# A change to a kernel

A Trainium2 kernel in raw Bass. Each change is traced through the code before it is run; then its result is given, and at the end why.

## The inputs

From the reference program:

~~~python
D_MODEL = 1024
BATCH = 1
SEQ = 1024
DEPTH = 1
CHUNK = 64
NORM_EPS = 1e-6
HG_HEADS = 4
HG_DK = 128
HG_DV = 128
HG_KEY = HG_HEADS * HG_DK
HG_VAL = HG_HEADS * HG_DV
GLA_HEADS = 4
GLA_DK = 64
GLA_DV = 128
GLA_KEY = GLA_HEADS * GLA_DK
GLA_VAL = GLA_HEADS * GLA_DV
GLA_RANK = 16
GLA_TAU = 16.0
ML_HEADS = 4
ML_DK = 64
ML_DV = 128
ML_KEY = ML_HEADS * ML_DK
ML_VAL = ML_HEADS * ML_DV
CONV_K = 4
D_MIX = HG_VAL + GLA_VAL + ML_VAL
SEGMENTS = (
    ("hg_q", HG_KEY), ("hg_f", HG_KEY), ("hg_i", HG_VAL), ("hg_z", HG_VAL),
    ("gla_q", GLA_KEY), ("gla_k", GLA_KEY), ("gla_v", GLA_VAL), ("gla_a", GLA_RANK), ("gla_z", GLA_VAL),
    ("ml_q", ML_KEY), ("ml_k", ML_KEY), ("ml_v", ML_VAL), ("ml_i", ML_HEADS), ("ml_f", ML_HEADS),
    ("ml_o", ML_VAL), ("ml_z", ML_VAL),
)
N_IN = (3 * HG_KEY + HG_VAL) - HG_KEY + HG_VAL + (2 * GLA_KEY + 2 * GLA_VAL + GLA_RANK) + (2 * ML_KEY + 3 * ML_VAL + 2 * ML_HEADS)
_first_inputs = first_inputs
RET_HEADS = 4
def setup_inputs(seed=0):
    out = dict(first_inputs(seed))
    for name, value in second_inputs(seed + 1).items():
        if name != "x":
            out[name + "_2"] = value
    for name, value in third_inputs(seed + 2).items():
        if name != "x":
            out[name + "_3"] = value
    return out
def setup_inputs(seed=0):
    import zlib
    import numpy as np
    out = dict(_drawn_inputs(seed))
    spreads = {}
    factors = {}
    for name, (base, spread) in spreads.items():
        noise = np.random.default_rng([zlib.crc32(name.encode()), seed]).standard_normal(out[name].shape)
        drawn = base * np.exp(spread * noise) if base else spread * noise
        out[name] = jnp.asarray(drawn.astype(out[name].dtype))
    for name, factor in factors.items():
        out[name] = (out[name] * factor).astype(out[name].dtype)
    return out
~~~

## The kernel

This version passes the check below. Parts that the changes do not touch are left out, as marked.

~~~python
from contextlib import ExitStack
import numpy as np
import concourse.bass as bass
from concourse import mybir
from concourse.alu_op_type import AluOpType as ALU
ACT = mybir.ActivationFunctionType
F32 = mybir.dt.float32
U32 = mybir.dt.uint32
P = 128
T = 1024
D = 1024
KD = D // P
C = 128
NCH = T // C
# ... lines 15 to 17 left out
def segments(sizes):
    at, out = 0, {}
# ... lines 20 to 35 left out
def per_chunk(mat):
    return mat.unsqueeze(1).to_broadcast([P, NCH, C])
def bits(mask):
    return per_chunk(mask.bitcast(U32))
def chunks(ap, n=NCH):
    return ap.rearrange("p (c t) -> p c t", c=n)
class Stage:
# ... lines 43 to 54 left out
    def sb(self, name, shape, dt=F32):
        return self.ctx.enter_context(self.nc.sbuf_tensor(f"{self.name}_{name}", shape, dt))
# ... lines 57 to 60 left out
        block = self.ctx.enter_context(self.nc.Block())
        @block.gpsimd
        def _(pool):
            for s in Stage.ended:
                pool.sem_clear(s)
# ... lines 66 to 85 left out
def load_tiles(sp, core, st, wt, slots, loaded, proj_done, first, ntile, units):
    for t in range(ntile):
        sp.dma_start(slots[:, t, :], wt[(first + t) * P:(first + t + 1) * P, :]).then_inc(loaded[t], 16)
    if units > 1:
        with sp.Fori(1, units) as u:
            for t in range(ntile):
                at = sp.snap(u * (ntile * P) + (first + t) * P)
                sp.wait_ge(proj_done, u * ntile + (t + 1 - ntile))
                sp.dma_start(slots[:, t, :], wt[bass.ds(at, P), :]).then_inc(loaded[t], 16)
def load_input(core, x_dram):
    nc = core.nc
    with Stage(nc, "ldx") as st:
        xin = st.sb("xin", [P, 2, D])
        loaded = [st.sem("x_loaded0"), st.sem("x_loaded1")]
        turned, kept = st.sem("turned"), st.sem("kept")
        block = st.block()
        @block.sync
        def _(sp):
            for c in range(NCH):
                if c >= 2:
                    sp.wait_ge(turned, c - 1)
                sp.dma_start(xin[:, c % 2, :], x_dram[c * P:(c + 1) * P, :]).then_inc(loaded[c % 2], 16)
# ... lines 108 to 118 left out
        def _(dve):
            for c in range(NCH):
                dve.wait_ge(turned, c + 1)
                dve.tensor_copy(core.xT[:, :, c * C:(c + 1) * C], chunks(pair(core, c % 2))).then_inc(kept, 1)
def rms_norm(core, name, src, gain, dst, eps=NORM_EPS):
# ... lines 124 to 127 left out
        block = st.block()
        @block.scalar
        def _(act):
            for k in range(KD):
                if k >= 2:
                    act.wait_ge(summed, k - 1)
                act.activation(sq[:, k % 2, :], src[:, k, :], ACT.Square).then_inc(squared, 1)
            act.wait_ge(summed, KD)
            act.activation(rstd[:, :], pair(core, 0), ACT.Sqrt, bias=core.const(eps)).then_inc(rooted, 1)
        @block.tensor
        def _(pe):
            for k in range(KD):
                pe.wait_ge(squared, k + 1)
                for half in range(2):
                    ins = pe.matmul(pair(core, 0)[:, half * 512:half * 512 + 512], core.mean_d[:, :],
                                    sq[:, k % 2, half * 512:half * 512 + 512],
                                    start=(k == 0), stop=(k == KD - 1))
                ins.then_inc(summed, 1)
        @block.vector
        def _(dve):
            dve.wait_ge(rooted, 1)
            step = Chain(dve, normed)
            step(dve.reciprocal(rstd[:, :], rstd[:, :]))
            for k in range(KD):
                dve.scalar_tensor_tensor(dst[:, k, :], src[:, k, :], core.col(gain, k), rstd[:, :],
                                         ALU.mult, ALU.mult)
def out_projection(core, name, y, nk, wt, dst, gate=None):
# ... lines 155 to 158 left out
        block = st.block()
        @block.sync
        def _(sp):
            for s in range(2):
                sp.dma_start(w[:, s, :], wt[s * P:(s + 1) * P, :]).then_inc(loaded[s], 16)
            with sp.Fori(1, KD // 2) as i:
                for s in range(2):
                    sp.wait_ge(done, 2 * i + (s - 1))
                    sp.dma_start(w[:, s, :], wt[bass.ds(i * (2 * P) + s * P, P), :]).then_inc(loaded[s], 16)
        @block.tensor
        def _(pe):
            with pe.Fori(0, KD // 2) as i:
                for s in range(2):
                    pe.wait_ge(loaded[s], 16 * i + 16)
                    pe.wait_ge(added, 2 * i + (s + 1))
                    project_features(pe, pair(core, s), w[:, s, :], y, nk=nk).then_inc(done, 1)
        @block.vector
        def _(dve):
            dve.sem_inc(added, 2)
            with dve.Fori(0, KD // 2) as i:
                for s in range(2):
                    dve.wait_ge(done, 2 * i + (s + 1))
                    o = dst[:, bass.ds(2 * i + s, 1), :].rearrange("p a t -> p (a t)")
                    dve.tensor_tensor(o, pair(core, s), o, ALU.add).then_inc(added, 1)
def store_output(core, src, out_dram):
    with Stage(core.nc, "out") as st:
        rows = st.sb("rows", [P, 2, D])
        stored = [st.sem("stored0"), st.sem("stored1")]
        turned, copied = st.sem("turned"), st.sem("copied")
        block = st.block()
        @block.tensor
        def _(pe):
            for c in range(NCH):
                if c >= 2:
                    pe.wait_ge(copied, c - 1)
                for k in range(KD):
                    ins = pe.transpose(pair(core, c % 2)[:, k * P:(k + 1) * P],
                                       src[:, k, c * C:(c + 1) * C], core.ident[:, :])
                ins.then_inc(turned, 1)
        @block.vector
        def _(dve):
            for c in range(NCH):
                dve.wait_ge(turned, c + 1)
                if c >= 2:
                    dve.wait_ge(stored[c % 2], 16 * (c // 2))
                dve.tensor_copy(rows[:, c % 2, :], pair(core, c % 2)).then_inc(copied, 1)
        @block.sync
        def _(sp):
            for c in range(NCH):
                sp.wait_ge(copied, c + 1)
                sp.dma_start(out_dram[c * P:(c + 1) * P, :], rows[:, c % 2, :]).then_inc(stored[c % 2], 16)
            for s in range(2):
                sp.wait_ge(stored[s], 16 * (NCH // 2))
LEVELS = 7
def level_views(ap, lvl):
    v = ap.rearrange("p (n two m) -> p n two m", two=2, m=1 << lvl)
    return v[:, :, 0, :], v[:, :, 1, :]
# ... lines 216 to 226 left out
        block = st.block()
        @block.sync
        def _(sp):
            sp.dma_start(w[:, :], wt[tile * P:(tile + 1) * P, :]).then_inc(w_loaded, 16)
            sp.dma_start(wa2[:, :], w_a2).then_inc(a2_loaded, 16)
# ... lines 232 to 268 left out
        e, one = st.sb("e", [P, 4]), st.sb("one", [P, 4])
        dve_step, exped, shifted = st.sem("dve_step"), st.sem("exped"), st.sem("shifted")
        block = st.block()
# ... lines 272 to 275 left out
        def _(dve):
            step = Chain(dve, dve_step)
            dve.tensor_tensor(e[:, :], logits, logits, ALU.subtract).then_inc(shifted, 1)
            dve.wait_ge(exped, 1)
            step(dve.reciprocal(one[:, :], e[:, :]))
            step(dve.tensor_tensor(e[:, :], e[:, :], one[:, :], ALU.mult))
            step(dve.tensor_tensor(lb, e[:, :], e[:, :], ALU.subtract))
            step(dve.tensor_scalar(om, lb, -1.0, 1.0, ALU.mult, ALU.add))
        @block.scalar
        def _(act):
            act.wait_ge(shifted, 1)
            act.activation(e[:, :], e[:, :], ACT.Exp).then_inc(exped, 1)
def vector_decay_branch(core, name, nsub, units, wt, first, col_q, col_k, col_z, brow, wcol, y, gl=None):
# ... lines 289 to 292 left out
    with Stage(core.nc, name) as st:
# ... lines 294 to 302 left out
        S = {n: st.sem(n) for n in (
            "proj_done", "evacuated", "unit_free", "qk_ready", "gate_ready", "log_ready", "expo_ready", "expd",
            "factors", "level_done", "att_kept", "keys_turned", "keys_kept", "update_done", "state_ready",
            "out_done", "squared", "mean_done", "rooted", "dve_step", "passed")}
        A, B = [pair(core, 0), pair(core, 1)], [pair(core, 2), pair(core, 3)]
        Bflat = core.ps[:, 4 * 512:8 * 512]
        def rows(sub):
            return slice(sub * 64, sub * 64 + 64) if nsub == 2 else slice(0, P)
        block = st.block()
        @block.sync
        def _(sp):
            load_tiles(sp, core, st, wt, w, loaded, S["proj_done"], first, nt, units)
# ... lines 315 to 408 left out
        def _(dve):
            per = (2 if hg else 1) + (NCH - 3) + 1 + 3 * nsub - 1
# ... lines 411 to 486 left out
def ml_gates(core, wt, tile, rows_dram, cols):
    H = 4
# ... lines 489 to 495 left out
        block = st.block()
        @block.sync
        def _(sp):
            sp.dma_start(w[:, :], wt[tile * P:(tile + 1) * P, :]).then_inc(w_loaded, 16)
            sp.wait_ge(exped, 1)
            for n, r in enumerate((b, eb, em)):
                sp.dma_start(rows_dram[n * H:(n + 1) * H, :], r[:, :]).then_inc(stored, 16)
            sp.wait_ge(stored, 48)
# ... lines 504 to 548 left out
def mlstm_branch(core, wt, first, rows_dram, cols, y):
    order = ["q", "k", "v0", "v1", "o0", "o1", "z0", "z1"]
    nt, ring, units, nsub, H = len(order), 4, 2, 2, 4
    colv = cols[:, :].rearrange("p (n c h) -> p n c h", n=3, c=NCH)
    with Stage(core.nc, "ml") as st:
# ... lines 554 to 566 left out
        S = {n: st.sem(n) for n in (
            "proj_done", "evacuated", "unit_free", "conv_done", "silu_done", "qk_ready", "expo_ready", "expd",
            "prod_done", "att_ready", "keys_turned", "keys_kept", "update_done", "state_ready", "out_done",
            "h_ready", "squared", "mean_done", "rooted", "dve_step")}
        A, B = [pair(core, 0), pair(core, 1)], [pair(core, 2), pair(core, 3)]
        Bflat = core.ps[:, 4 * 512:8 * 512]
        N0 = (NCH - 1) * nsub * P
        def rows(sub):
            return slice(sub * 64, sub * 64 + 64)
        block = st.block()
        @block.sync
        def _(sp):
            def unit(u, head):
                if not head:
                    sp.wait_ge(S["unit_free"], u + 1)
                for t in range(nt):
                    at = (u * (nt * P) + (first + t) * P) if not head else (first + t) * P
# ... lines 584 to 677 left out
        def _(dve):
            per = 1 + 2 * 3 + 3 * nsub + 1 + (NCH - 1) + 5 * nsub + (3 * nsub - 1)
# ... lines 680 to 749 left out
        core.hT = st.sb("hT", [P, KD, T])
        core.brow = st.sb("brow", [1, 3 * 512])
# ... lines 752 to 756 left out
            def _(sp):
                sp.dma_start(core.brow[:, :], d["b1_vrow"]).then_inc(got, 16)
                sp.wait_ge(got, 16)
# ... lines 760 to 774 left out
RH, RDK, RDV = 4, 256, 512
# ... lines 776 to 826 left out
        block = st.block()
# ... lines 828 to 838 left out
        def _(pe):
            with pe.Fori(0, KD // 2) as i:
                for s in range(2):
                    pe.wait_ge(g_loaded[s], 16 * i + 16)
                    pe.wait_ge(w_loaded[s], 16 * i + 16)
                    pe.wait_ge(added, 2 * i + (s + 1))
                    project_features(pe, pair(core, 2 + s), g[:, s, :], h)
                    project_features(pe, pair(core, s), w[:, s, :], y, nk=nk).then_inc(done, 1)
        @block.scalar
        def _(act):
            with act.Fori(0, KD // 2) as i:
                for s in range(2):
                    act.wait_ge(done, 2 * i + (s + 1))
                    act.activation(sg[:, s, :], pair(core, 2 + s), ACT.Sigmoid).then_inc(gate_ready, 1)
# ... lines 853 to 866 left out
def retention_branch(core, wt, d):
    order = ["q0", "q1", "k0", "k1", "v0", "v1", "v2", "v3", "g0", "g1", "g2", "g3"]
    nt, ring, units, NV = len(order), 4, RH, RDV // P
    with Stage(core.nc, "ret") as st:
# ... lines 871 to 879 left out
        R = st.sb("R", [P, 2, 2 * RDV])
        turn = ktok[:, :, :].rearrange("p c d -> p (c d)").rearrange("p (a t) -> p a t", a=2)
        sq = v[:, :, :, :].rearrange("p c n d -> p (c n d)").rearrange("p (n t) -> p n t", n=NV)
        S = {n: st.sem(n) for n in (
            "tables", "proj_done", "evacuated", "unit_free", "roped", "prod_done", "att_ready", "q_decayed",
            "keys_turned", "keys_kept", "update_done", "r_ready", "out_done", "o_kept", "mean_done", "centred",
            "squared", "var_done", "rooted", "o_ready", "stored", "o_free", "dve_step", "passed")}
        A, B = [pair(core, 0), pair(core, 1)], [pair(core, 2), pair(core, 3)]
        block = st.block()
        @block.sync
        def _(sp):
# ... lines 891 to 911 left out
            for j in range(NV):
                at = ((units - 1) * NV + j) * P
# ... lines 914 to 970 left out
        def _(act):
            with act.Fori(0, units) as u:
# ... lines 973 to 987 left out
                for c in range(NCH):
                    act.wait_ge(S["out_done"], u * NCH + (c + 1))
                    src = A[0][:, (c % 2) * 512:(c % 2) * 512 + 512].rearrange("p (n t) -> p n t", n=NV)
                    act.activation(o[:, :, c * C:c * C + C], src, ACT.Copy).then_inc(S["o_kept"], 1)
# ... lines 992 to 996 left out
        def _(dve):
            per = 2 * 2 + 2
            dve.sem_inc(S["unit_free"], 1)
            dve.wait_ge(S["tables"], 32)
            with dve.Fori(0, units) as u:
# ... lines 1002 to 1018 left out
                for c in range(NCH - 1):
# ... lines 1020 to 1022 left out
                    else:
                        dve.wait_ge(S["out_done"], u * NCH + c)
# ... lines 1025 to 1039 left out
                dve.sem_inc(S["unit_free"], 1)
                step.ends(per)
def conv_branch(core, wt, first, uT, gate):
    nt = 3
    with Stage(core.nc, "conv") as st:
# ... lines 1045 to 1049 left out
        block = st.block()
        @block.sync
        def _(sp):
            load_tiles(sp, core, st, wt, w, loaded, proj_done, first, nt, KD)
        @block.tensor
        def _(pe):
            with pe.Fori(0, KD) as u:
                for t in range(nt):
                    pe.wait_ge(loaded[t], 16 * u + 16)
                    pe.wait_ge(evacuated, u * nt + (t + 1))
                    project_features(pe, pair(core, t), w[:, t, :], core.hT).then_inc(proj_done, 1)
        @block.scalar
        def _(act):
            act.sem_inc(evacuated, nt)
# ... lines 1064 to 1089 left out
        block = st.block()
# ... lines 1091 to 1131 left out
        core.hT = st.sb("hT", [P, KD, T])
# ... lines 1133 to 1141 left out
                def _(sp):
                    for n in range(RH * RDV // P):
                        sp.dma_start(o[:, n, :], d["o_park"][n * P:(n + 1) * P, :]).then_inc(got, 16)
                    sp.wait_ge(got, 16 * (RH * RDV // P))
# ... lines 1146 to 1153 left out
SBW, SSH, RWW = 512, 16, 512
# ... lines 1155 to 1191 left out
    same = s // 64 == t // 64
# ... lines 1193 to 1195 left out
def park(core, src, dram, back=False):
    with Stage(core.nc, "unpark" if back else "park") as st:
        moved = st.sem("moved")
        block = st.block()
        @block.sync
        def _(sp):
            for k in range(KD):
                a, b = dram[k * P:(k + 1) * P, :], src[:, k, :]
                sp.dma_start(*((b, a) if back else (a, b))).then_inc(moved, 16)
            sp.wait_ge(moved, 16 * KD)
def spans(lo):
    return [(max(lo, h * 512), h * 512 + 512) for h in range(2) if lo < h * 512 + 512]
def stick_breaking_branch(core, wt, y):
    order = ["q", "k", "v", "g"]
    nt, units = 4, 4
    steps = [(b, sub) for b in reversed(range(NCH)) for sub in range(2)]
    NS = len(steps)
    with Stage(core.nc, "sb") as st:
# ... lines 1214 to 1220 left out
        S = {n: st.sem(n) for n in (
            "proj_done", "evacuated", "unit_free", "q_scaled", "z_done", "mag_ready", "softened", "keep_ready",
            "sum_done", "att_expd", "att_ready", "out_done", "dve_step", "act_step")}
        Z, O = [pair(core, 0), pair(core, 1)], pair(core, 2)
        def rows(sub):
            return slice(sub * 64, sub * 64 + 64)
        block = st.block()
        @block.sync
        def _(sp):
            load_tiles(sp, core, st, wt, w, loaded, S["proj_done"], SB_TILE, nt, units)
        @block.tensor
        def _(pe):
            with pe.Fori(0, units) as u:
# ... lines 1234 to 1242 left out
                for n in range(NS + 2):
# ... lines 1244 to 1261 left out
                    if n >= 2:
# ... lines 1263 to 1273 left out
                        ins.then_inc(S["out_done"], 1)
        @block.scalar
        def _(act):
            with act.Fori(0, units) as u:
# ... lines 1278 to 1288 left out
                for n in range(NS + 1):
# ... lines 1290 to 1295 left out
                    if n >= 1:
                        b, sub = steps[n - 1]
                        act.wait_ge(S["sum_done"], u * NS + n)
                        if n >= 3:
                            act.wait_ge(S["out_done"], u * NS + (n - 2))
# ... lines 1301 to 1303 left out
        def _(dve):
            dve.memset(zeros[:, :], 0.0)
            dve.memset(diag[:, :, :], 0.0).then_inc(S["unit_free"], 1)
            per = 2 * NS
            with dve.Fori(0, units) as u:
# ... lines 1309 to 1311 left out
                for n in range(NS + 1):
# ... lines 1313 to 1324 left out
                    if n >= 1:
# ... lines 1326 to 1328 left out
                        if b < NCH - 1:
                            dve.wait_ge(S["out_done"], u * NS + (n - 2))
# ... lines 1331 to 1336 left out
                dve.wait_ge(S["out_done"], u * NS + NS)
# ... lines 1338 to 1340 left out
def ssd_gates(core, wt, rows_dram, cols, bt, ct, btok, cb):
    H = SSH
    with Stage(core.nc, "ssdgate") as st:
        w = st.sb("w", [P, 3, D])
        pre = st.sb("pre", [P, 2, 3 + T])
        raw, mag, dt, cs, ec, de = (st.sb(n, [H, T]) for n in ("raw", "mag", "dt", "cs", "ec", "de"))
# ... lines 1347 to 1351 left out
        block = st.block()
        @block.sync
        def _(sp):
            for n in range(3):
                sp.dma_start(w[:, n, :], wt[(SSD_TILE + n) * P:(SSD_TILE + n + 1) * P, :]).then_inc(w_loaded, 16)
            sp.wait_ge(exped, 1)
            sp.dma_start(rows_dram[0:H, :], cs[:, :]).then_inc(stored, 16)
            sp.dma_start(rows_dram[H:2 * H, :], ec[:, :]).then_inc(stored, 16)
            sp.wait_ge(stored, 32)
# ... lines 1361 to 1384 left out
        def _(act):
# ... lines 1386 to 1390 left out
            for n in range(2):
                act.wait_ge(proj_done, n + 2)
                act.activation(pre[:, n, 3:3 + T], pair(core, n), ACT.Copy).then_inc(evacuated, 1)
# ... lines 1394 to 1400 left out
            act.activation(btok[:, :, :], chunks(pair(core, 2)), ACT.Copy).then_inc(b_kept, 1)
        @block.vector
        def _(dve):
# ... lines 1404 to 1416 left out
            dve.tensor_tensor(chunks(de[:, :]), last, chunks(cs[:, :]), ALU.subtract).then_inc(cs_ready, 1)
# ... lines 1418 to 1433 left out
def ssd_branch(core, wt, rows_dram, cols, ct, btok, cb, y):
    units, per_group, H, nt = 8, 4, SSH, 2
    colv = cols[:, :].rearrange("p (n c h) -> p n c h", n=3, c=NCH)
    with Stage(core.nc, "ssd") as st:
# ... lines 1438 to 1444 left out
        S = {n: st.sem(n) for n in (
            "rows_loaded", "proj_done", "evacuated", "unit_free", "conv_done", "activated", "expo_ready", "expd", "att_ready",
            "x_turned", "x_ready", "update_done", "state_ready", "out_done", "dve_step")}
        A, B, X, U = (pair(core, n) for n in range(4))
        def g_rows(g):
            return slice(g * 64, g * 64 + 64)
        block = st.block()
# ... lines 1452 to 1462 left out
        def _(pe):
            for g in range(2):
                with pe.Fori(g * per_group, (g + 1) * per_group) as u:
# ... lines 1466 to 1474 left out
                    pe.wait_ge(S["x_ready"], u + 1)
# ... lines 1476 to 1490 left out
                    ins.then_inc(S["out_done"], 1)
        @block.scalar
        def _(act):
            with act.Fori(0, units) as u:
                act.wait_ge(S["proj_done"], u * 2 + 1)
                act.activation(pre[:, 3:3 + T], A, ACT.Copy).then_inc(S["evacuated"], 1)
# ... lines 1497 to 1504 left out
        def _(dve):
            per = 3 + 2 + 1 + 2 * (NCH - 2) + 1
            dve.memset(pre[:, 0:3], 0.0).then_inc(S["unit_free"], 1)
            for g in range(2):
                with dve.Fori(g * per_group, (g + 1) * per_group) as u:
# ... lines 1510 to 1534 left out
                    ins.then_inc(S["x_ready"], 1)
# ... lines 1536 to 1550 left out
                    dve.wait_ge(S["out_done"], u + 1)
# ... lines 1552 to 1555 left out
def rwkv_low_rank(core, wt, lo):
    with Stage(core.nc, "rwlo") as st:
        w = st.sb("w", [P, D])
        raw, delta = st.sb("raw", [P, 1 + T]), st.sb("delta", [P, T])
        w_loaded, done, kept, mixed, step_sem, out = (st.sem(n) for n in ("w_loaded", "done", "kept", "mixed", "dve_step", "out"))
        block = st.block()
        @block.sync
        def _(sp):
            sp.dma_start(w[:, :], wt[RW_LO * P:(RW_LO + 1) * P, :]).then_inc(w_loaded, 16)
        @block.tensor
        def _(pe):
            pe.wait_ge(w_loaded, 16)
            project_features(pe, pair(core, 0), w, core.hT).then_inc(done, 1)
        @block.scalar
        def _(act):
            act.wait_ge(done, 1)
            act.activation(raw[:, 1:], pair(core, 0), ACT.Copy).then_inc(kept, 1)
            act.wait_ge(mixed, 1)
            act.activation(lo[0:64, :], lo[0:64, :], ACT.Tanh).then_inc(out, 1)
        @block.vector
        def _(dve):
            step = Chain(dve, step_sem)
            step(dve.memset(raw[:, 0:1], 0.0))
            dve.wait_ge(kept, 1)
            step(dve.tensor_tensor(delta[:, :], raw[:, 0:T], raw[:, 1:], ALU.subtract))
            dve.scalar_tensor_tensor(lo[:, :], delta[:, :], core.col("mu_lo", 0), raw[:, 1:], ALU.mult, ALU.add) \
                .then_inc(mixed, 1)
def rwkv_branch(core, wt, w_up, lo, F, y):
    order = ["r", "k", "v", "g"]
    nt, units = 4, 4
    r, k, v, kk, b, lw, cum, bonus = (F[:, n, :] for n in range(8))
    NL = LEVELS - 1
    with Stage(core.nc, "rw") as st:
        w = st.sb("w", [P, nt, D])
        up = st.sb("up", [P, P])
        loaded = [st.sem(f"w_loaded{t}") for t in range(nt)]
# ... lines 1592 to 1608 stand in the diff
            return slice(sub * 64, sub * 64 + 64)
        def cs(c):
            return slice(c * C, c * C + C)
        block = st.block()
        @block.sync
        def _(sp):
            with sp.Fori(0, units) as u:
                sp.wait_ge(S["unit_free"], u + 1)
                for t in range(nt):
                    sp.dma_start(w[:, t, :], wt[bass.ds(u * (nt * P) + (RW_TILE + t) * P, P), :]).then_inc(loaded[t], 16)
                sp.dma_start(up[:, :], w_up[bass.ds(u * P, P), :]).then_inc(S["up_loaded"], 16)
        @block.tensor
        def _(pe):
            def block_sum(mat, src, dst):
                for half in range(2):
                    h = slice(half * 512, half * 512 + 512)
# ... lines 1625 to 1630 left out
            def by_chunk(dst, lhs, rhs):
                for c in range(NCH):
                    ins = pe.matmul(dst[:, cs(c)], lhs[:, cs(c)], rhs[:, cs(c)], start=True, stop=True)
                return ins
            with pe.Fori(0, units) as u:
                pe.wait_ge(S["unit_free"], u + 1)
                for t in range(nt):
# ... lines 1638 to 1640 left out
                    project_features(pe, (PA, PB)[t % 2], w[:, t, :], core.hT).then_inc(S["proj_done"], 1)
                pe.wait_ge(S["up_loaded"], 16 * u + 16)
                for half in range(2):
                    h = slice(half * 512, half * 512 + 512)
                    pe.matmul(PC[:, h], up[0:64, :], lo[0:64, h], start=True, stop=True)
                    ins = pe.matmul(PD[:, h], up[64:128, :], lo[64:128, h], start=True, stop=True)
# ... lines 1647 to 1649 left out
                block_sum(core.same_head[:, :], tmp, PA).then_inc(S["normed"], 1)
                pe.wait_ge(S["bonus_in"], u + 1)
                block_sum(core.same_head[:, :], bonus, PB).then_inc(S["bonus_done"], 1)
                pe.wait_ge(S["factors"], u + 1)
                for n, src in enumerate((v, b, k, kk)):
                    dst = (PA, PC, PD, PB)[n]
# ... lines 1656 to 1666 stand in the diff
                    products(PD, b, r, sub).then_inc(S["prods"], 1)
# ... lines 1668 to 1684 stand in the diff
                    ins.then_inc(S["w_done"], 1)
                    pe.wait_ge(S["w_kept"], e + 1)
# ... lines 1687 to 1710 stand in the diff
        @block.scalar
        def _(act):
            with act.Fori(0, units) as u:
                for t in range(nt):
                    act.wait_ge(S["proj_done"], u * nt + (t + 1))
                    act.wait_ge(S["raw_free"], u * nt + (t + 1))
                    act.activation(raw[:, 1:], (PA, PB)[t % 2], ACT.Copy).then_inc(S["evacuated"], 1)
                act.wait_ge(S["low_done"], u + 1)
                act.activation(lw, PC, ACT.Sigmoid, bias=core.col_at("w0", u))
                act.activation(b, PD, ACT.Sigmoid, bias=core.col_at("a0", u)).then_inc(S["low_kept"], 1)
# ... lines 1721 to 1726 left out
                act.activation(tmp[:, :], PA, ACT.Sqrt).then_inc(S["rooted"], 1)
                act.wait_ge(S["cum_ready"], u + 1)
                act.activation(gc[:, 0:NCH - 1], gc[:, 0:NCH - 1], ACT.Exp)
                act.activation(lw, lw, ACT.Exp)
                act.activation(tmp[:, :], cum, ACT.Exp, scale=-1.0).then_inc(S["expd"], 1)
                act.wait_ge(S["expd"], u * 2 + 1)
                act.activation(cum, cum, ACT.Exp).then_inc(S["expd"], 1)
                for n in range(4):
                    act.wait_ge(S["turned"], u * 4 + (n + 1))
                    act.activation(tok[:, n, :, :], chunks((PA, PC, PD, PB)[n]), ACT.Copy).then_inc(S["tok_ready"], 1)
# ... lines 1737 to 1761 stand in the diff
                for t, (dst, what) in enumerate(((r, "r"), (k, "k"), (v, "v"), (yo, "g"))):
                    dve.wait_ge(S["evacuated"], u * nt + (t + 1))
                    step(dve.tensor_tensor(bonus, raw[:, 0:T], raw[:, 1:], ALU.subtract))
                    dve.scalar_tensor_tensor(dst, bonus, core.col_at("mu_" + what, u), raw[:, 1:], ALU.mult, ALU.add) \
                        .then_inc(S["mixed"], 1)
                    dve.wait_ge(S["mixed"], u * nt + (t + 1))
                    dve.sem_inc(S["raw_free"], 1)
# ... lines 1769 to 1778 left out
                step(dve.tensor_scalar(lw, lw, -float(np.exp(-0.5)), None, ALU.mult))
                for c in range(NCH):
                    ins = dve.tensor_tensor_scan(cum[:, cs(c)], lw[:, cs(c)], lw[:, cs(c)], 0.0, ALU.add, ALU.bypass)
                step(ins)
                cc = chunks(cum)
                last, mid = cc[:, :, C - 1:C], cc[:, :, C // 2 - 1:C // 2]
                gv = gc[:, :].unsqueeze(2)
                step(dve.tensor_tensor(gv[:, 0:NCH - 1, :], last[:, 0:NCH - 1, :], mid[:, 0:NCH - 1, :], ALU.subtract))
                step(dve.tensor_tensor(gv[:, 0:NCH - 1, :], gv[:, 0:NCH - 1, :], mid[:, 1:NCH, :], ALU.add))
                step(dve.tensor_tensor(chunks(WT[:, :]), cc, mid.to_broadcast([P, NCH, C]), ALU.subtract))
                step(dve.tensor_tensor(lw, WT[:, :], lw, ALU.subtract))
                dve.tensor_copy(cum, WT[:, :]).then_inc(S["cum_ready"], 1)
                dve.wait_ge(S["bonus_done"], u + 1)
                step(dve.tensor_tensor(bonus, PB, v, ALU.mult))
                dve.wait_ge(S["expd"], u * 2 + 2)
                dve.tensor_tensor(r, r, cum, ALU.mult)
                dve.tensor_tensor(kk, kk, lw, ALU.mult)
                dve.scalar_tensor_tensor(b, b, -1.0, tmp[:, :], ALU.mult, ALU.mult)
                dve.tensor_tensor(k, k, tmp[:, :], ALU.mult).then_inc(S["factors"], 1)
                for sub in range(2):
                    e = u * 2 + sub
                    eye = per_chunk(core.ident[:, :])
# ... lines 1801 to 1844 stand in the diff
                step(dve.reciprocal(tmp[:, :], tmp[:, :]))
                step(dve.scalar_tensor_tensor(lw, lw, core.col_at("rw_ln_g", u), tmp[:, :], ALU.mult, ALU.mult))
                step(dve.scalar_tensor_tensor(lw, lw, core.col_at("rw_ln_b", u), bonus, ALU.add, ALU.add))
                dve.wait_ge(S["silu_done"], u + 1)
                dve.tensor_tensor(yo, yo, lw, ALU.mult).then_inc(S["unit_free"], 1)
                step.ends(per)
def block_3(core, d):
    nc = core.nc
    with Stage(nc, "b3") as st:
        core.hT = st.sb("hT", [P, KD, T])
        mats, masks = st.sb("mats", [P, 3, P]), st.sb("masks", [P, 3, P])
        core.same_head, core.mean_head, core.triangle = (mats[:, n, :] for n in range(3))
        core.strict, core.upto, core.level0_T = (masks[:, n, :] for n in range(3))
# ... lines 1858 to 1861 left out
            def _(sp):
                sp.dma_start(mats[:, :, :].rearrange("p a b -> p (a b)"), d["c_mat3"]).then_inc(got, 16)
                sp.dma_start(masks[:, :, :].rearrange("p a b -> p (a b)"), d["c_mask3"]).then_inc(got, 16)
                sp.wait_ge(got, 32)
# ... lines 1866 to 1930 left out
def pack_columns(i):
    index, parts, at = {}, [], 0
# ... lines 1933 to 1971 left out
def build(nc, d, out, index, blocks=(1, 2, 3)):
    core = Core()
    core.nc, core.index = nc, index
    Stage.ended = []
    with ExitStack() as ctx:
        core.ps = ctx.enter_context(nc.psum_tensor("ps", [P, 8 * 512], F32))
        core.xT = ctx.enter_context(nc.sbuf_tensor("xT", [P, KD, T], F32))
        core.cols = ctx.enter_context(nc.sbuf_tensor("cols_sb", list(d["cols"].shape), F32))
        core.col = lambda name, n: core.cols[:, index[name] + n:index[name] + n + 1]
        core.col_at = lambda name, n: core.cols[:, bass.ds(n + index[name], 1)]
        core.const = lambda v: core.col(v, 0)
        names = ["ident", "ones", "mean_d", "mean_p", "mean_v", "tri"]
        tiles = {n: ctx.enter_context(nc.sbuf_tensor("c_" + n + "_sb", [P, P], F32)) for n in names}
        core.ident, core.ones, core.mean_d, core.mean_p, core.mean_v, core.tri = (tiles[n] for n in names)
        core.level_mask = ctx.enter_context(nc.sbuf_tensor("level_mask", [P, LEVELS, P], F32))
        with Stage(nc, "consts") as st:
# ... lines 1988 to 1990 left out
            def _(sp):
                for n in names:
                    sp.dma_start(tiles[n][:, :], d["c_" + n]).then_inc(got, 16)
                sp.dma_start(core.level_mask[:, :, :].rearrange("p l t -> p (l t)"), d["c_level_mask"]).then_inc(got, 16)
                sp.dma_start(core.cols[:, :], d["cols"]).then_inc(got, 16)
                sp.wait_ge(got, 16 * (len(names) + 2))
# ... lines 1997 to 2018 left out
~~~

## The check

Each version is built for the chip and then run in the instruction-level simulator with its race detector on. The run must end, and the outputs must be finite and agree with the reference within bounds. A version can fail by a data race, a semaphore race, a deadlock, NaN or inf, wrong values, a read of memory that it has not written, or a refusal by the build. The simulator fills memory that was never written with NaN and refuses most reads of bytes that still belong to an earlier tile. The race detector takes semaphore waits and drains, with what follows from them, as order. Queue order serves between TensorE's matmuls and transposes, except in the row-tile case below; on another engine it does not order a compute instruction's write after an earlier compute instruction's read, whatever the distance. It also counts as data races, when nothing orders them, two engines on one PSUM bank and 32-partition quadrant, reads included; two matmuls from different row tiles of one tiling mode into one bank and quadrant; and two Pool instructions in which different Q7 cores both read or both write the same 16 partitions, the cores being counted from each operand's start partition. A wait on an engine's compute instruction covers its earlier compute instructions. Most reads of SBUF or PSUM bytes last written under another tensor's name are refused, padding included.

## Change 1, to the kernel above

~~~diff
--- before.py
+++ after.py
@@ -1592,17 +1592,20 @@
         raw = st.sb("raw", [P, 1 + T])
         tmp = st.sb("tmp", [P, T])
         tok = st.sb("tok", [P, 4, NCH, P])
-        at, ak, ab, ar = (st.sb(n, [P, T]) for n in ("at", "ak", "ab", "ar"))
-        X, XT, Y, al = (st.sb(n, [P, T]) for n in ("X", "XT", "Y", "al"))
+        at, ak = (st.sb(n, [P, T]) for n in ("at", "ak"))
+        ab, ar = (st.sb(n, [P, 2, T]) for n in ("ab", "ar"))
+        X, XT, al1 = (st.sb(n, [P, T]) for n in ("X", "XT", "al1"))
+        Y, al = v, (cum, al1)
         WT = st.sb("WT", [P, T])
-        G, U0, sa = (st.sb(n, [P, NCH, 64]) for n in ("G", "U0", "sa"))
+        G = st.sb("G", [P, NCH, 64])
+        U0, sa = (st.sb(n, [P, NCH, 2, 64]) for n in ("U0", "sa"))
         M = st.sb("M", [P, NCH, 64])
         gc = st.sb("gc", [P, NCH])
         S = {n: st.sem(n) for n in (
             "up_loaded", "proj_done", "evacuated", "unit_free", "raw_free", "mixed", "silu_done", "low_done", "low_kept",
             "kk_raw", "squared", "normed", "rooted", "bonus_in", "bonus_done", "cum_ready", "expd", "factors", "turned", "tok_ready",
             "prods", "prods2", "kept", "level_a", "y_done", "y_kept", "xyx", "x_ready", "w_done", "w_kept",
-            "g_done", "g_kept", "u_done", "u_kept", "sa_done", "sa_ready", "m_done", "m_ready", "out_done", "out_kept",
+            "u_done", "u_kept", "sa_done", "sa_ready", "m_done", "m_ready", "out_done", "out_kept",
             "mean_done", "centred", "sq2", "var_done", "rooted2", "dve_step", "passed")}
         PA, PB, PC, PD = (pair(core, n) for n in range(4))
         def rows(sub):
@@ -1656,11 +1659,11 @@
                     for c in range(NCH):
                         ins = pe.transpose(dst[:, cs(c)], src[:, cs(c)], core.ident[:, :])
                     ins.then_inc(S["turned"], 1)
+                pe.wait_ge(S["tok_ready"], u * 4 + 4)
                 for sub in range(2):
                     e = u * 2 + sub
-                    pe.wait_ge(S["tok_ready"], u * 4 + 4)
                     if sub:
-                        pe.wait_ge(S["out_kept"], u * 2 + 1)
+                        pe.wait_ge(S["u_kept"], u * 2 + 1)
                     products(PA, b, kk, sub)
                     products(PB, kk, b, sub)
                     products(PC, k, kk, sub)
@@ -1668,17 +1671,26 @@
                     pe.wait_ge(S["kept"], e * 2 + 1)
                     products(PC, k, r, sub).then_inc(S["prods2"], 1)
                     for l in range(1, LEVELS):
-                        n = e * NL + l
-                        pe.wait_ge(S["level_a"], n)
-                        if l == 1:
-                            pe.wait_ge(S["kept"], e * 2 + 2)
-                        else:
-                            pe.wait_ge(S["x_ready"], n - 1)
-                        by_chunk(PD, al, X).then_inc(S["y_done"], 1)
-                        pe.wait_ge(S["y_kept"], n)
-                        by_chunk(PA, XT, Y)
-                        by_chunk(PB, Y, XT).then_inc(S["xyx"], 1)
-                    pe.wait_ge(S["x_ready"], e * NL + NL)
+                        n = e * NL + (l - 1)
+                        pe.wait_ge(S["level_a"], n + 1)
+                        for hf in range(2):
+                            if l > 1:
+                                pe.wait_ge(S["x_ready"], n * 2 + (hf - 1))
+                            elif hf == 0:
+                                pe.wait_ge(S["kept"], e * 2 + 2)
+                            for c in range(hf * NCH // 2, (hf + 1) * NCH // 2):
+                                ins = pe.matmul(PD[:, cs(c)], al[l % 2][:, cs(c)], X[:, cs(c)], start=True, stop=True)
+                            ins.then_inc(S["y_done"], 1)
+                        for hf in range(2):
+                            pe.wait_ge(S["y_kept"], n * 2 + (hf + 1))
+                            for c in range(hf * NCH // 2, (hf + 1) * NCH // 2):
+                                if l < NL:
+                                    pe.matmul(level_views(PA[:, cs(c)], l)[0], XT[:, cs(c)],
+                                              level_views(Y[:, cs(c)], l)[0], start=True, stop=True)
+                                ins = pe.matmul(level_views(PB[:, cs(c)], l)[1], Y[:, cs(c)],
+                                                level_views(XT[:, cs(c)], l)[1], start=True, stop=True)
+                            ins.then_inc(S["xyx"], 1)
+                    pe.wait_ge(S["x_ready"], (e * NL + NL) * 2)
                     for c in range(NCH):
                         pe.matmul(PC[rows(sub), cs(c)], tok[:, 3, c, rows(sub)], XT[:, cs(c)], start=True, stop=True)
                         ins = pe.matmul(PD[:, c * 64:c * 64 + 64], ak[:, cs(c)], tok[:, 0, c, rows(sub)], start=True, stop=True)
@@ -1687,24 +1699,37 @@
                     for c in range(NCH):
                         ins = pe.matmul(PA[:, c * 64:c * 64 + 64], XT[:, cs(c)], G[:, c, :], start=True, stop=True)
                     ins.then_inc(S["u_done"], 1)
-                    for c in range(NCH):
-                        if c:
-                            pe.wait_ge(S["m_ready"], e * (NCH - 1) + c)
-                            pe.matmul(PB[:, c * 64:c * 64 + 64], WT[rows(sub), cs(c)], M[rows(sub), c, :],
-                                      start=True, stop=True).then_inc(S["sa_done"], 1)
-                        pe.wait_ge(S["sa_ready"], e * NCH + (c + 1))
-                        if c < NCH - 1:
-                            o = PC[rows(sub), c * 64:c * 64 + 64]
-                            pe.matmul(o, tok[:, 2, c, rows(sub)], tok[:, 0, c, rows(sub)], start=True, stop=False)
-                            pe.matmul(o, tok[:, 1, c, rows(sub)], sa[:, c, :], start=False, stop=True).then_inc(S["m_done"], 1)
+                pe.wait_ge(S["u_kept"], u * 2 + 2)
+                for c in range(NCH):
+                    if c:
+                        pe.wait_ge(S["m_ready"], u * (NCH - 1) + c)
+                        for sub in range(2):
+                            ins = pe.matmul(PB[:, sub * 512 + c * 64:sub * 512 + c * 64 + 64], WT[rows(sub), cs(c)],
+                                            M[rows(sub), c, :], start=True, stop=True)
+                        ins.then_inc(S["sa_done"], 1)
+                    if c < NCH - 1:
+                        mc = slice(c * 64, c * 64 + 64)
+                        for sub in range(2):
+                            pe.matmul(PC[rows(sub), mc], tok[:, 2, c, rows(sub)], tok[:, 0, c, rows(sub)],
+                                      start=True, stop=False)
+                            if c:
+                                pe.matmul(PC[rows(sub), mc], core.ident[rows(sub), rows(sub)], M[rows(sub), c, :],
+                                          start=False, stop=False)
+                    pe.wait_ge(S["sa_ready"], u * NCH + (c + 1))
+                    if c < NCH - 1:
+                        for sub in range(2):
+                            ins = pe.matmul(PC[rows(sub), mc], tok[:, 1, c, rows(sub)], sa[:, c, sub, :],
+                                            start=False, stop=True)
+                        ins.then_inc(S["m_done"], 1)
+                for sub in range(2):
                     for c in range(NCH):
                         o = PD[rows(sub), cs(c)]
-                        pe.matmul(o, tok[:, 0, c, rows(sub)], ar[:, cs(c)], start=True, stop=False)
-                        ins = pe.matmul(o, sa[:, c, :], ab[:, cs(c)], start=False, stop=(c == 0))
+                        pe.matmul(o, tok[:, 0, c, rows(sub)], ar[:, sub, cs(c)], start=True, stop=False)
+                        ins = pe.matmul(o, sa[:, c, sub, :], ab[:, sub, cs(c)], start=False, stop=(c == 0))
                         if c:
                             ins = pe.matmul(o, M[rows(sub), c, :], r[rows(sub), cs(c)], start=False, stop=True)
-                    ins.then_inc(S["out_done"], 1)
-                pe.wait_ge(S["out_kept"], u * 2 + 2)
+                ins.then_inc(S["out_done"], 1)
+                pe.wait_ge(S["out_kept"], u + 1)
                 block_sum(core.mean_head[:, :], lw, PA).then_inc(S["mean_done"], 1)
                 pe.wait_ge(S["sq2"], u + 1)
                 block_sum(core.mean_head[:, :], cum, PB).then_inc(S["var_done"], 1)
@@ -1737,25 +1762,36 @@
                 for sub in range(2):
                     e = u * 2 + sub
                     for l in range(1, LEVELS):
-                        act.wait_ge(S["y_done"], e * NL + l)
-                        act.activation(Y[:, :], PD, ACT.Copy).then_inc(S["y_kept"], 1)
+                        for hf in range(2):
+                            h = slice(hf * 512, hf * 512 + 512)
+                            act.wait_ge(S["y_done"], (e * NL + (l - 1)) * 2 + (hf + 1))
+                            act.activation(Y[:, h], PD[:, h], ACT.Copy).then_inc(S["y_kept"], 1)
                     act.wait_ge(S["w_done"], e + 1)
                     act.activation(WT[rows(sub), :], PC[rows(sub), :], ACT.Copy)
                     act.activation(G[:, :, :], PD[:, 0:NCH * 64].rearrange("p (c i) -> p c i", c=NCH), ACT.Copy) \
                         .then_inc(S["w_kept"], 1)
-                    act.wait_ge(S["out_done"], e + 1)
-                    act.activation(lw[rows(sub), :], PD[rows(sub), :], ACT.Copy).then_inc(S["out_kept"], 1)
+                act.wait_ge(S["out_done"], u + 1)
+                act.activation(lw, PD, ACT.Copy).then_inc(S["out_kept"], 1)
                 act.wait_ge(S["centred"], u + 1)
                 act.activation(cum, lw, ACT.Square).then_inc(S["sq2"], 1)
                 act.wait_ge(S["var_done"], u + 1)
                 act.activation(tmp[:, :], PB, ACT.Sqrt, bias=core.const(GN_EPS)).then_inc(S["rooted2"], 1)
+        @block.gpsimd
+        def _(pool):
+            with pool.Fori(0, 2 * units) as e:
+                pool.wait_ge(S["kept"], e * 2 + 1)
+                for l in range(1, LEVELS):
+                    if l >= 3:
+                        pool.wait_ge(S["y_done"], (e * NL + (l - 2)) * 2)
+                    pool.tensor_tensor(chunks(al[l % 2][:, :]), chunks(at[:, :]), per_chunk(core.level_mask[:, l, :]),
+                                       ALU.mult).then_inc(S["level_a"], 1)
         @block.vector
         def _(dve):
-            for a in (at, ak, ab, ar):
-                ins = dve.memset(a[:, :], 0.0)
+            for a in (at[:, :], ak[:, :], ab[:, :, :], ar[:, :, :]):
+                dve.memset(a, 0.0)
             dve.memset(raw[:, 0:1], 0.0).then_inc(S["unit_free"], 1)
             dve.sem_inc(S["raw_free"], 1)
-            per = 4 + 3 + 2 + 7 + 2 * (1 + NCH - 2) + 3
+            per = 4 + 3 + 2 + 7 + 2 + 3
             with dve.Fori(0, units) as u:
                 step = Chain(dve, S["dve_step"], u * per)
                 yo = flat(y[:, bass.ds(u, 1), :])
@@ -1801,44 +1837,38 @@
                     dve.tensor_copy(chunks(X[:, :]), eye)
                     step(dve.tensor_copy(chunks(XT[:, :]), eye))
                     wait_alone(dve, S["prods"], e + 1, S["passed"])
-                    dve.copy_predicated(chunks(ak[:, :]), bits(core.strict[:, :]), chunks(PC))
-                    dve.copy_predicated(chunks(ab[:, :]), bits(core.upto[:, :]), chunks(PD))
                     dve.copy_predicated(chunks(at[:, :]), bits(core.strict[:, :]), chunks(PA))
                     dve.copy_predicated(chunks(XT[:, :]), bits(core.level_mask[:, 0, :]), chunks(PA))
-                    dve.copy_predicated(chunks(X[:, :]), bits(core.level0_T[:, :]), chunks(PB)).then_inc(S["kept"], 1)
-                    dve.wait_ge(S["kept"], e * 2 + 1)
-                    dve.tensor_tensor(chunks(al[:, :]), chunks(at[:, :]), per_chunk(core.level_mask[:, 1, :]), ALU.mult) \
-                        .then_inc(S["level_a"], 1)
+                    dve.copy_predicated(chunks(X[:, :]), bits(core.level0_T[:, :]), chunks(PB))
+                    dve.copy_predicated(chunks(ak[:, :]), bits(core.strict[:, :]), chunks(PC)).then_inc(S["kept"], 1)
+                    dve.copy_predicated(chunks(ab[:, sub, :]), bits(core.upto[:, :]), chunks(PD))
                     wait_alone(dve, S["prods2"], e + 1, S["passed"])
-                    dve.copy_predicated(chunks(ar[:, :]), bits(core.upto[:, :]), chunks(PC)).then_inc(S["kept"], 1)
+                    dve.copy_predicated(chunks(ar[:, sub, :]), bits(core.upto[:, :]), chunks(PC)).then_inc(S["kept"], 1)
                     for l in range(1, LEVELS):
-                        dve.wait_ge(S["xyx"], e * NL + l)
-                        if l < NL:
-                            dve.tensor_tensor(chunks(al[:, :]), chunks(at[:, :]), per_chunk(core.level_mask[:, l + 1, :]), ALU.mult) \
-                                .then_inc(S["level_a"], 1)
-                        dve.tensor_tensor(X[:, :], X[:, :], PA, ALU.add)
-                        dve.tensor_tensor(XT[:, :], XT[:, :], PB, ALU.add).then_inc(S["x_ready"], 1)
-                        dve.wait_ge(S["x_ready"], e * NL + l)
+                        for hf in range(2):
+                            n = (e * NL + (l - 1)) * 2 + (hf + 1)
+                            h = slice(hf * 512, hf * 512 + 512)
+                            dve.wait_ge(S["xyx"], n)
+                            if l < NL:
+                                xe = level_views(X[:, h], l)[0]
+                                dve.tensor_tensor(xe, xe, level_views(PA[:, h], l)[0], ALU.add)
+                            xo = level_views(XT[:, h], l)[1]
+                            dve.tensor_tensor(xo, xo, level_views(PB[:, h], l)[1], ALU.add).then_inc(S["x_ready"], 1)
                     dve.wait_ge(S["u_done"], e + 1)
                     uc = PA[:, 0:NCH * 64].rearrange("p (c i) -> p c i", c=NCH)
-                    dve.tensor_copy(U0[:, 1:, :], uc[:, 1:, :])
-                    dve.tensor_copy(sa[:, 0, :], uc[:, 0, :]).then_inc(S["sa_ready"], 1)
-                    for c in range(NCH):
-                        if c:
-                            dve.wait_ge(S["sa_done"], e * (NCH - 1) + c)
-                            dve.tensor_tensor(sa[:, c, :], PB[:, c * 64:c * 64 + 64], U0[:, c, :], ALU.add) \
-                                .then_inc(S["sa_ready"], 1)
-                        if c < NCH - 1:
-                            dve.wait_ge(S["m_done"], e * (NCH - 1) + (c + 1))
-                            o, g = PC[rows(sub), c * 64:c * 64 + 64], gc[rows(sub), c:c + 1]
-                            nxt = M[rows(sub), c + 1, :]
-                            if c:
-                                step(dve.tensor_tensor(nxt, o, M[rows(sub), c, :], ALU.add))
-                                ins = dve.tensor_scalar(nxt, nxt, g, None, ALU.mult)
-                            else:
-                                ins = dve.tensor_scalar(nxt, o, g, None, ALU.mult)
-                            ins.then_inc(S["m_ready"], 1)
-                            dve.wait_ge(S["m_ready"], e * (NCH - 1) + (c + 1))
+                    dve.tensor_copy(sa[:, 0, sub, :], uc[:, 0, :])
+                    dve.tensor_copy(U0[:, 1:, sub, :], uc[:, 1:, :]).then_inc(S["u_kept"], 1)
+                dve.wait_ge(S["u_kept"], u * 2 + 2)
+                dve.sem_inc(S["sa_ready"], 1)
+                for c in range(NCH):
+                    if c:
+                        dve.wait_ge(S["sa_done"], u * (NCH - 1) + c)
+                        dve.tensor_tensor(sa[:, c, :, :], PB.rearrange("p (a n) -> p a n", a=2)[:, :, c * 64:c * 64 + 64],
+                                          U0[:, c, :, :], ALU.add).then_inc(S["sa_ready"], 1)
+                    if c < NCH - 1:
+                        dve.wait_ge(S["m_done"], u * (NCH - 1) + (c + 1))
+                        dve.tensor_scalar(M[:, c + 1, :], PC[:, c * 64:c * 64 + 64], gc[:, c:c + 1], None, ALU.mult) \
+                            .then_inc(S["m_ready"], 1)
                 dve.wait_ge(S["mean_done"], u + 1)
                 dve.tensor_tensor(lw, lw, PA, ALU.subtract).then_inc(S["centred"], 1)
                 dve.wait_ge(S["rooted2"], u + 1)
~~~

### Trace

1. Inventory of the hunks, in order.
- Allocation: `ab`, `ar` become [P,2,T]; `U0`, `sa` become [P,NCH,2,64]; `Y` becomes `v`; `al` becomes `(cum, al1)`; `g_done` and `g_kept` go.
- PE head of `sub`: the `tok_ready` wait is hoisted, and sub 1 waits `u_kept` instead of `out_kept`.
- PE levels: split into 512-column halves, with even or odd column views; `y_done`, `y_kept`, `xyx`, `x_ready` count two per level.
- PE recurrence: both heads in one chunk loop, with PB bank per head, an identity matmul into PC, and one `out_done` per unit.
- ACT: half copies into Y, and one `out_kept` per unit.
- Pool: a new stream makes `al` and raises `level_a`.
- DVE: `per` changes, `kept` moves to the `ak` copy, adds go by halves, and the state update is one `tensor_scalar`.

2. Space. `ab`/`ar` add 8 KiB, `U0`/`sa` add 4 KiB, and dropping `Y` with one `al` saves 4 KiB, so the net is +8 KiB per partition. The allocations of `y` and `lo` are in omitted lines, so the total cannot be formed.

3. Is `v` dead when ACT writes Y? Its readers are the `bonus` product on DVE (before `factors`) and the PE transposes (before `turned`). ACT first writes after `y_done`, which PE raises after both. The next unit's write of `v` comes after DVE's `xyx` waits, and thus after all reads of Y. `Y`, `v` and `cum` are views of the one tensor `F`, so no other name owns the bytes.

4. Is `cum` dead when Pool writes level 2? The last readers are ACT's Exp and DVE's `r * cum`, both before `factors`; Pool waits `kept`, which DVE raises later. The previous unit's PE read of `cum` for `var_done` precedes that too. ACT's `Square` into `cum` waits `centred`, after PE has finished level 6. Nothing reads the old `cum` in between.

5. Pool slots. At e=0, l=1 it writes `al1`, l=2 `cum`, l=3 waits `y_done` 2 and reuses `al1`; 2 is both halves of level 1. l=6 waits 8, which is level 4, the last reader of `cum`. For e=1, l=1 waits `kept` 3, which follows `prods` 2, which PE raises after every level of e=0. PE waits `level_a` at `n + 1`: 1 to 6, then 7 to 12. `at` is rewritten only after PE has seen all six `level_a`, so Pool's reads are over. Pool touches SBUF only, and all operands start at partition 0, so no two cores share partitions.

6. `kept` moved ahead of the `ab` copy. PE, on `e*2+1`, writes PC, whose reader `ak` carries the increment. PD, still read by `ab`, is first written by level 1 after `kept` `e*2+2`, on the later `ar` copy. Different banks are in use meanwhile.

7. Level counts, e=0. l=1: n=0, halves give `y_done` 1, 2; ACT waits 1, 2 and gives `y_kept` 1, 2; PE waits 1, 2 and gives `xyx` 1, 2; DVE waits 1, 2 and gives `x_ready` 1, 2. l=2: n=1, PE waits `x_ready` 1 then 2. l=6: n=5, waits 9 and 10; the end waits 12. For e=1 the first DVE wait is 13. All agree.

8. Bank conflicts within the levels: half 0 is columns 0–511, one bank, and half 1 the next. ACT reads PD half 0 while PE writes half 1. DVE reads PA and PB half 0 while PE writes half 1; PE writes half 0 again only after that half's `x_ready`. PD half 0 is rewritten after its `y_kept`. Each `start=True` clears bits of its bank, but no group accumulates here, so nothing is lost.

9. The removed `dve.wait_ge(S["x_ready"], ...)`: does the next in-place add on X race? Its `xyx` wait depends on PE having waited the earlier `x_ready` for that half, so the order stands. PE's reads of XT for that half also end before `xyx`.

10. Algebra of the column views. XT takes the strictly upper level-0 entries of PA, so `al` holds (row even, column odd) blocks; Y = alᵀX has only even columns. X·Y then fills even columns and YᵀXT odd columns, exactly the `[0]` and `[1]` views. At l=6 X is not updated, but afterwards only XT is read. 2m is at most 128, so 512-column views align with chunks.

11. Sub 1 reuse. `u_kept` sits on the `U0` copy, after the `sa` copy, so PA is free. PB was consumed by `x_ready`, PC and PD by `w_kept`. DVE's eye writes to X and XT follow `u_done`, which covers PE's reads. `ab` and `ar` now have a slot per head, as their readers run after both heads.

12. Chunk loop. `sa_ready`: `sem_inc` gives u*8+1 after `u_kept` u*2+2, then seven adds reach u*8+8; PE waits 1 to 8. `sa_done` and `m_done` rise 7 per unit, matching their waits; `m_ready` likewise. No wait is circular: at c=1 PE waits `m_ready` 1, raises `sa_done` 1, DVE adds, PE finishes `m_done` 2.

13. Row tiles. The two `WT` matmuls use rows 0–63 and 64–127, but write PB banks 0 and 1. The identity matmuls use the two row tiles, but each writes PC only in its own quadrants (0–1, 2–3). The Trainium skill on PSUM says the `first_mm` clear covers bank × written quadrants, so head 1's `start=True` leaves head 0's open group intact. `sa` then accumulates onto bits still set.

14. DVE reads PC after `m_done`; PE's next PC write waits `m_ready`. DVE reads both PB banks while PE writes only PC; PB is rewritten after `sa_ready`. The value is (kᵀv + M + bᵀsa)·g, as formerly. M slot 0 is never read.

15. Output. All `out` groups complete one by one in PD; M row tiles again have separate quadrants. `out_done` and `out_kept` are u+1 on each side. M and `sa` are rewritten in the next unit, after DVE's `mean_done` wait.

16. `per`: each sub now has one `step` (XT eye) and the NCH-2 steps of M are gone, so 2·(1+6) becomes 2. The added operands each have at most one PSUM input and Pool has none.

17. Weighing: no fault is found. The riskiest accesses are Pool's writes to `cum` beside PE's reads, closed by `pool.wait_ge(S["y_done"], (e * NL + (l - 2)) * 2)`, and the interleaved PC groups, closed by quadrant separation. The remaining doubt is the unseen space total. The forecast is a pass.

Verdict before the run: it passes the check (chance of passing: 83 in 100).

### Result

The version passed the check.

## Why change 1 passed

A near version failed with a data race:

~~~text
PsumBankConflict: PSUM bank conflict (core 0): PE WRITE(ps) and the earlier PE WRITE(ps) both use PSUM bank 2, partitions 0-31, and nothing orders them: the earlier instruction is PE instruction #6575 and engine PE is only synchronized with PE instructions through #6574. PSUM collision: two Tensor Engine matmuls from different row tiles (stationary operands at SBUF partitions 0 and 64, tiling mode 64x128) write the same PSUM bank quadrant (partitions 0-127 and 0-127) without ordering. The PE array runs different row tiles of one tiling mode concurrently; on trn2 this is NRT error 1004 (PSUM_COLLISION) at 4 or more fp32 columns per matmul and silently wrong sums at 1-2 columns.
[cut]
~~~

From that version to this one:

~~~diff
--- before.py
+++ after.py
@@ -1705,5 +1705,5 @@
                         pe.wait_ge(S["m_ready"], u * (NCH - 1) + c)
                         for sub in range(2):
-                            ins = pe.matmul(PB[:, (c * 2 + sub) * 64:(c * 2 + sub + 1) * 64], WT[rows(sub), cs(c)],
+                            ins = pe.matmul(PB[:, sub * 512 + c * 64:sub * 512 + c * 64 + 64], WT[rows(sub), cs(c)],
                                             M[rows(sub), c, :], start=True, stop=True)
                         ins.then_inc(S["sa_done"], 1)
@@ -1864,5 +1864,5 @@
                     if c:
                         dve.wait_ge(S["sa_done"], u * (NCH - 1) + c)
-                        dve.tensor_tensor(sa[:, c, :, :], PB[:, c * P:c * P + P].rearrange("p (a i) -> p a i", a=2),
+                        dve.tensor_tensor(sa[:, c, :, :], PB.rearrange("p (a n) -> p a n", a=2)[:, :, c * 64:c * 64 + 64],
                                           U0[:, c, :, :], ALU.add).then_inc(S["sa_ready"], 1)
                     if c < NCH - 1:
~~~

The weakest place is the pair of matmuls that form `sa_done`. Their stationary operands, `WT[rows(sub), cs(c)]`, sit at partitions 0 and 64, so they are two row tiles, issued back to back, and each writes all 128 partitions.

The deciding rule stands in the check's own text, and the message and the skill page on PSUM agree: two different row tiles of one tiling mode may not write one bank and quadrant unordered, and queue order does not serve there.

The output slice `PB[:, sub * 512 + c * 64:sub * 512 + c * 64 + 64]` keeps it right. A bank holds 512 fp32 columns, so head 0 always writes PB's first bank and head 1 its second.

The near version packed both heads: `(c * 2 + sub) * 64` gives, at c=1, columns 128–191 and 192–255 of one bank. The message names PSUM bank 2, tiles at partitions 0 and 64, and mode 64x128; by the code each of the two writes 64 columns. The pair is likely this first one. The DVE read moves with it, through `PB.rearrange("p (a n) -> p a n", a=2)`.

The other row-tile pairs that the change brings together, the identity matmuls into PC and the `M` matmuls into PD, write `rows(sub)`, so they share banks but not quadrants.

On a chip. No chip run of this version is shown, and a pass in the simulator leaves that open.

The trace in hindsight. The forecast was right. Step 13 decided it: it names the two `WT` matmuls as row tiles and puts their outputs in different banks, the point on which the near version failed. Step 17 named Pool's writes to `cum` and the PC groups as riskiest and passed over this pair, though step 13 had closed it. Step 10 rests partly on the contents of `core.strict` and `core.level_mask`, which are not printed; the pass settles that the values agree. Step 2 left the space total open; the build accepted it.

To carry over. When two heads whose stationary operands start at partitions 0 and 64 are merged into one loop and their matmuls, of one tiling mode, are issued unordered, check that their outputs differ in PSUM bank or in 32-partition quadrants; disjoint columns of one bank are not enough.
